# A change to a kernel

A Trainium2 kernel in raw Bass. Each change is traced through the code before it is run; then its result is given, and at the end why.

## The inputs

From the reference program:

~~~python
D_MODEL = 1024
BATCH = 1
SEQ = 1024
DEPTH = 1
DEC_BATCH = 8
DEC_SEQ = 1
PAST_LEN = 2048
PAGE_SIZE = 128
HEAD_DIM = 64
A_HEADS = 8
KV_HEADS = 2
GROUP = A_HEADS // KV_HEADS
CMP_STRIDE = 16
CMP_LEN = 2 * CMP_STRIDE
SEL_BLOCK = 64
N_SELECT = 16
WINDOW = 512
Q_BLOCK = 128
ATTN_SCALE = HEAD_DIM ** -0.5
B_HEADS = 8
B_DK = 128
B_DV = 64
HGRN_CHUNK = 32
D_FF = 4 * D_MODEL
DEEPNORM_ALPHA = (2.0 * DEPTH) ** 0.25
DEEPNORM_BETA = (8.0 * DEPTH) ** -0.25
LN_EPS = 1e-5
NEG = -1e30
FORCE = 1e6
Q_A = A_HEADS * HEAD_DIM
KV_A = 2 * KV_HEADS * HEAD_DIM
GATE_A = 3 * A_HEADS
Q_B = B_HEADS * B_DK
F_B = B_HEADS * B_DK
I_B = B_HEADS * B_DV
G_B = B_HEADS * B_DV
MERGE = 2 * D_MODEL
SPLITS = (Q_A, KV_A, KV_A, KV_A, GATE_A, Q_B, F_B, I_B, G_B, MERGE)
D_IN = Q_A + 3 * KV_A + GATE_A + Q_B + F_B + I_B + G_B + MERGE
kernel_name = 'nsa_hgrn2_deepnorm_hybrid_step'
~~~

## The kernel

This version passes the check below. Parts that the changes do not touch are left out, as marked.

~~~python
from contextlib import ExitStack
import numpy as np
import concourse.bass as bass
from concourse import mybir
F32 = mybir.dt.float32
F32R = mybir.dt.float32r
BF16 = mybir.dt.bfloat16
I32 = mybir.dt.int32
U32 = mybir.dt.uint32
ALU = mybir.AluOpType
ACT = mybir.ActivationFunctionType
AX = mybir.AxisListType
P = 128
D = 1024
KD = D // P
SEQ = 1024
NQ = SEQ // P
NB = 8
T = SEQ + NB
HD = 64
GROUPS = 2
PAGES = 16
PAST = 2048
STRIDE = 16
NCMP_P = SEQ // STRIDE
NCMP_S = PAST // STRIDE
CMP_LEN = 32
WINDOW = 512
# ... lines 29 to 32 left out
DV = 64
CH = 32
NCH = SEQ // CH
F_FF = 4096
NEG = -1e30
# ... lines 38 to 40 left out
NROW = NB * 8
# ... lines 42 to 44 left out
def constants():
# ... lines 46 to 55 left out
    end = STRIDE * n + CMP_LEN - 1
# ... lines 57 to 63 left out
    b = np.arange(NBLK_S)
# ... lines 65 to 67 left out
    put("ownT", (row[None, :] // 8 == np.arange(NB)[:, None]).astype(np.float32))
    put("headsel", (row[:, None] % 8 == np.arange(8)[None, :]).astype(np.float32))
    put("pagespread", (p[None, :] // 8 == np.arange(PAGES)[:, None]).astype(np.float32))
    put("own", (row[:, None] // 8 == np.arange(NB)[None, :]).astype(np.float32))
    put("rowb", np.repeat(np.eye(NB)[:, :, None], P, axis=2))
    put("half", np.stack([2.0 * (p % 8), 2.0 * (p % 8) + 1], axis=1))
    at, out = 0, []
    for name, a in parts.items():
        CONSTS[name] = (at, a.shape[1])
        at += a.shape[1]
        out.append(a)
    return np.concatenate(out, axis=1)
def positions():
    end = STRIDE * np.arange(NCMP_P) + CMP_LEN - 1
    return np.concatenate([np.arange(SEQ), end, end]).astype(np.float32)[None, :]
RANK_C, RANK_J = 8, 5
RANK_TABLE = {}
def block_order():
    p, row = np.arange(P), np.arange(NROW)
    chunk, pair = p // 16, p % 16
    b = np.arange(RANK_C * RANK_J)
    own = RANK_J * chunk[:, None] + np.arange(RANK_J)[None, :]
    forced = (b == 0) | (b == NBLK_S - 1) | (b == NBLK_S - 2)
    spread = np.zeros((P, P))
    spread[0:NROW] = row[:, None] // 4 == pair[None, :]
    parts = {"before": b[None, None, 0:NBLK_S] < own[:, :, None],
             "gsum": spread,
             "gspread": row[None, :] // 4 == pair[:, None],
             "mine": chunk[:, None] == np.arange(RANK_C)[None, :],
             "free": np.broadcast_to(np.where(forced | (b >= NBLK_S), 0.0, 1.0), (P, RANK_C * RANK_J)),
             "forced": np.broadcast_to(np.where(forced, FORCE, 0.0), (P, RANK_C * RANK_J))}
    at, out = 0, []
# ... lines 100 to 104 left out
    return np.ascontiguousarray(np.concatenate(out, axis=1))
def decode_biases():
# ... lines 107 to 111 left out
    cmp = np.where(c < NCMP_S - 1, slope[:, None] * (STRIDE * c + CMP_LEN - 1 - PAST), NEG)
    zero = np.zeros((NROW, 1))
    return np.concatenate([sel.reshape(NROW, -1), zero, win.reshape(NROW, -1), zero, cmp], axis=1).astype(np.float32)
class Steps:
    def __init__(self, eng, sem):
        self.eng, self.sem, self.n = eng, sem, 0
    def __call__(self, ins):
        ins.then_inc(self.sem, 1)
        self.n += 1
        self.eng.wait_ge(self.sem, self.n)
def hybrid_step(nc, x_p, x_s, c_cmp, c_sel, c_win, state, table, w_in, cmp_w, cmp_pos, lb_logits, norm_g,
                w_br_a, w_br_b, w_out, ln1_g, ln1_b, w_up, w_down, ln2_g, ln2_b, consts, kpos, dbias, before_d,
                y_p, y_s_out, cmp_p, sel_p, win_p, hg_p, cmp_s, sel_s, win_s, hg_s):
    with ExitStack() as ctx:
        def sb(name, shape, dt=F32):
# ... lines 127 to 132 left out
        def const(name, rows=P):
            at, n = CONSTS[name]
            return K[0:rows, at:at + n]
        ident = const("ident")
        at, n = CONSTS["cmpmask"]
        masks = sb("masks", [P, at + n], BF16)
        def mask(name, i=0, n=P):
            at = CONSTS[name][0] + i * n
            return masks[:, at:at + n]
# ... lines 142 to 148 left out
        WR = 4
        wring_at = (nc.sbuf_base + 31) // 32 * 32
        wring = sb("wring", [P, WR, KD, P])
        ARENA = 32328
        arena_at = (nc.sbuf_base + 31) // 32 * 32
        arena = sb("arena", [P, ARENA])
        PS = ctx.enter_context(nc.psum_tensor("PS", [P, 8, 512], F32))
        xh_kept = nc.dram_tensor("x_high_kept", [P, KD * T], F32).ap().rearrange("p (k t) -> p k t", k=KD)
        vd_kept = nc.dram_tensor("v_decode_kept", [NB, HG * DV], F32).ap()
        aT_kept = nc.dram_tensor("attn_kept", [P, 4 * SEQ], F32).ap().rearrange("p (j t) -> p j t", j=4)
        def rounded(name, base, at, *dims):
            assert base + 4 * (at + int(np.prod(dims))) <= arena_at + 4 * ARENA
            return nc.alloc_sbuf_tensor_at(name, [P, *dims], F32R, offset=base + 4 * at)
        def view(at, *dims, rows=P):
            n = int(np.prod(dims))
            assert at + n <= ARENA, (at, n)
            v = arena[0:rows, at:at + n]
            names = "abcd"[:len(dims)]
            if len(dims) > 1:
                v = v.rearrange(f"p ({' '.join(names)}) -> p {' '.join(names)}",
                                **{names[i]: dims[i] for i in range(1, len(dims))})
            return v
# ... lines 171 to 178 left out
        qrows = arena[:, o:o + NB * (NROW + 8)].rearrange("p (b c) -> p b c", b=NB)[:, :, 0:8]
# ... lines 180 to 183 left out
        tabi = view(o, NB, rows=PAGES).bitcast(I32); o += NB
        tabf = view(o, NB, rows=PAGES); o += NB
        o_kept = o = (o + 7) // 8 * 8
        hA = view(o, 10, T); o += 10 * T
        o_x = o
        o_k1 = o; o += 2 * SEQ
        pr = view(o, 4 * 512); o += 4 * 512
        PT = [view(o + 1024 * i, 2, 512) for i in range(3)]; o += 3 * 1024
        o = o_x + KD * T + 2 * KD * P
        o_cw = o
# ... lines 194 to 202 stand in the diff
        hG = view(o_kept + 3 * T, T, rows=24)
        posrow = arena[64:65, o_kept + 3 * T:o_kept + 3 * T + SEQ]
        cmpT = view(o_kept + 2 * T, 4, NCMP_P, rows=HD)
        cmpK = view(o_kept + 2 * T + 4 * NCMP_P, 4, NCMP_P, rows=HD)
        def probs(j, c0, n):
            return pr[:, 512 * first_bank(j) + c0:512 * first_bank(j) + c0 + n]
        xhA = rounded("x_high_att", arena_at, o_x, KD, T)
# ... lines 210 to 220 stand in the diff
        c_in, mk_act = sem("consts_loaded"), sem("masks_ready")
        x_in = [sem(f"x_in{i}") for i in range(3)]
        xt_ps, xt_act, xt_dve = sem("xt_turned"), sem("xt_copied_act"), sem("xt_copied_dve")
        w_in_s = [sem(f"w_loaded{i}") for i in range(WR)]
# ... lines 225 to 231 left out
        cp_ps, cp_act, cp_dve = sem("cmp_parts_ready"), sem("cmp_copied_and_k_high"), sem("cmp_steps_dve")
        kc_dve = sem("compressed_k_low")
        ka_act, ka_dve, ka_pool, pos_in = sem("k_high_staged"), sem("k_low_staged"), sem("positions_staged"), sem("positions_loaded")
# ... lines 235 to 256 left out
        def job(j):
            pair, i, wc, two = j // 32, j // 4 % NQ, j // 2 % 2, j % 2
            return 2 * pair + two, i, wc
        def blocks(j):
            h, i, wc = job(j)
# ... lines 262 to 278 left out
        def first_bank(j):
            return bank_at[j] % 4
# ... lines 281 to 299 left out
        K_HIGH_JOBS = (10, 14, 26, 30)
        SPARE = (0, 1, 3, 12, 13, 15)
        K_LOW_JOBS = [j for j in range(12, 64) if j % 16 in SPARE][:16]
        DECODE_Q_JOBS = [j for j in range(64, 112) if j % 16 in SPARE][:12]
        NSEL, NWIN = PAST + 1, WINDOW + 1
# ... lines 305 to 311 stand in the diff
        def keys_act(m):
            return NB + m + 1 + sum(x <= m for x in BOTH_ACT)
        def keys_dve(m):
            return m + 1 - sum(x <= m for x in BOTH_ACT)
        P_win = view(o, NWIN, rows=NROW); o += NWIN
        P_cmp = view(o, NCMP_S, rows=NROW); o += NCMP_S
        P_sel = view(o, NSEL, rows=NROW)
        o += NSEL
        cmpbias = view(o, NCMP_S, rows=NROW); o += NCMP_S
        kcd = view(o, NB, NCMP_S); o += NB * NCMP_S
        vcd = view(o, NB, P); o += NB * P
        g64 = view(o, 24, rows=NROW); o += 24
        grow = view(o, 4, rows=NROW); o += 4
        dsm = view(o, 32, rows=NROW); o += 32
# ... lines 326 to 330 left out
        vct = view(o + 4608, 2, NCMP_S)
# ... lines 332 to 399 left out
        at, n = CONSTS["causal"][0], NB * DV
# ... lines 401 to 511 left out
        BRANCH_PARTS = [(0, 0, 3, high_k, 0), (0, 3, 4, high_w, 0), (1, 0, 2, high_w, 1), (1, 2, 4, high_m, 0)]
# ... lines 513 to 517 left out
        def part_high(x, ci):
            _, k0, k1, tile, at = BRANCH_PARTS[x]
            c0, cn = CHUNKS[ci]
            return tile[:, at:at + k1 - k0, c0:c0 + cn]
        def part_of(pair, x, ci):
            ab, k0, k1, _, _ = BRANCH_PARTS[x]
# ... lines 524 to 535 left out
        NG = F_FF // (2 * P)
        NS = NG - 2
# ... lines 538 to 641 left out
        def _(sp):
# ... lines 643 to 760 left out
            for g in range(NG):
# ... lines 762 to 771 left out
                rows = w_down[0, 2 * P * g:2 * P * (g + 1), :]
# ... lines 773 to 786 left out
            for half in range(2):
                sp.wait_ge(y_s, len(SHARED) + half + 1)
                cols = slice(512 * half, 512 * (half + 1))
                sp.dma_start(y_p[0, P * (NQ - 1):SEQ, cols], x1[:, NQ - 1, cols]).then_inc(y_out, 16)
            sp.wait_ge(y_out, 16 * (NQ + 2))
        def split_product(pe, out, wh, wlow, xh, xlow, start=True, stop=True):
            tiles = len(wh)
# ... lines 794 to 806 left out
        def split_high(act, n, dst):
            m = units[n][2]
            act.wait_ge(w_in_s[n % WR], 32 * (n // WR + 1))
            act.activation(dst[:, :, 0:m], wring[:, n % WR, :, 0:m], ACT.Copy).then_inc(wh_act, 1)
# ... lines 811 to 848 left out
        def _(pe):
# ... lines 850 to 861 left out
            def first_unit(ci, half):
                c0, cn = CHUNKS[ci]
                tiles = range(4 * half, 4 * half + 4)
# ... lines 865 to 912 left out
            def kv_turn(t):
# ... lines 914 to 925 left out
                pe.transpose(PS[0:n, bank + 1, 256:280], hG[0:24, P * t:P * t + n], ident[0:24, 0:24]).then_inc(kt_ps, 1)
# ... lines 927 to 939 left out
            def scores(j):
                h, i, wc = job(j)
# ... lines 942 to 944 left out
                if j % 64 == 0:
                    pe.wait_ge(ka_act, (2, 6)[h // 4])
                    pe.wait_ge(ka_dve, (4, 20)[h // 4])
                    pe.wait_ge(ka_pool, (2, 5)[h // 4])
# ... lines 949 to 952 left out
                if j == 2:
                    pe.wait_ge(cp_act, 2)
                    pe.wait_ge(kc_dve, 2)
                    pe.wait_ge(ka_pool, 3)
                if held_by(j) >= 0:
                    pe.wait_ge(e_act, exps(held_by(j)))
                qa, qb = q1[h % 2][:, P * i:P * (i + 1)], q2[h % 2][0:65, P * i:P * (i + 1)]
                g = h // 4
                if not wc:
                    spans = [(0, g, k0, min(512, P * (i + 1) - k0), k0) for k0 in range(0, P * (i + 1), 512)]
                else:
# ... lines 964 to 983 stand in the diff
            def turn(j, gi):
                h, i, wc = job(j)
                if gi == 0:
                    pe.wait_ge(e_act, exps(j))
# ... lines 988 to 994 left out
                for b, (br, k0, n, col) in enumerate(groups(j)[gi]):
                    mm = pe.transpose(PS[0:n, 4 + turned % 2, P * b:P * (b + 1)], probs(j, col, n), ident)
                mm.then_inc(t_ps, 1)
            def pv(n):
                h, i, wc = job(2 * n)
# ... lines 1000 to 1005 left out
                for b, (br, k0, r, col) in enumerate(bl):
# ... lines 1007 to 1011 left out
                    for two in range(2):
                        c = P * ((br + 1) % 3)
                        mm = pe.matmul(PS[HD * two:HD * (two + 1), 6 + i % 2, c:c + P], v[0:r, :],
                                       PT[(2 * n + two) % 3][0:r, b // 4, P * (b % 4):P * (b % 4 + 1)],
                                       start=(wc == 0 and b == 0), stop=(br == 2 or b == len(bl) - 1 - wc),
                                       skip_group_check=True)
# ... lines 1018 to 1023 left out
            def turn_sum(n):
                pe.wait_ge(os_dve, 2 * n + 2)
                pe.transpose(PS[:, 6 + n % 2, 3 * P:4 * P], out_sum(n), ident).then_inc(ot_ps, 1)
# ... lines 1027 to 1095 left out
            def cmp_v_turn(b):
                pe.wait_ge(kv_d, b + 1)
                pe.transpose(PS[:, 4 + 2 * (b % 2), 256:384], vct[:, b % 2, :], ident).then_inc(vc_ps, 1)
# ... lines 1099 to 1129 left out
            for m in range(16):
# ... lines 1131 to 1141 left out
                if m == 3:
                    pe.wait_ge(pc_dve, 1)
                    pe.matmul(PS[:, 7, 0:NCMP_S], ranking("gsum")[0:NROW, :], P_cmp, start=True, stop=True).then_inc(rk_ps, 1)
                if m in (7, 8):
                    pe.wait_ge(rank_s, 1)
                    blocked = mask16[:, :, :, :].rearrange("p c j f -> p (c j f)")[:, 0:4 * (NBLK_S - 1)]
                    for s in range(2):
                        mm = pe.matmul(PS[NROW * s:NROW * (s + 1), 2 + (m - 7), :], spread16[:, :],
                                       blocked.unsqueeze(1).to_broadcast([P, 4, P]), start=False, stop=(m == 7),
                                       skip_group_check=True)
# ... lines 1152 to 1171 left out
            def decode_v(b, step):
                cols = slice(8 * b, 8 * b + 8)
# ... lines 1174 to 1182 left out
            for i, step in enumerate(order):
# ... lines 1184 to 1192 left out
                for q in range(2):
                    for c in range(4):
                        w, v = decode_v(4 * q + c, step)
                        mm = pe.matmul(PS[32 * c:32 * c + 8, 5 + q, 0:P], w, v, start=(i == 0), stop=(i == 22),
                                       skip_group_check=True)
# ... lines 1198 to 1314 left out
            def merge_gate(s, ab, h=None):
# ... lines 1316 to 1320 left out
                high = whM[:, 2 * (i % 2) + ab] if i else whH[:, n % 2]
# ... lines 1322 to 1403 left out
            for p, t in enumerate(LN_ORDER):
# ... lines 1405 to 1408 left out
                def split(out, k, half, start=False, stop=False):
                    cols = slice(512 * half, 512 * (half + 1))
# ... lines 1411 to 1466 left out
            def down_decode(g):
                pe.wait_ge(wd_in[g % 2], 16 * (g // 2 + 1))
                pe.wait_ge(sqd_dve, 2 * (g + 1))
                for c in range(4):
                    j, half = c // 2, c % 2
                    rows = wd_raw[:, c, :] if g < NS else wdn[:, g % 2, j, 512 * half:512 * (half + 1)]
# ... lines 1473 to 1487 left out
            def down_last():
                for e, (t, gs) in enumerate(LAST):
# ... lines 1490 to 1493 left out
                    for half in range(2):
                        d, cols = last_sum(e, half), slice(512 * half, 512 * (half + 1))
                        pe.wait_ge(dn_dve, d - 2)
                        split_product(pe, PS[:, 5 + d % 3, :], [hidden_last[g % 2][2][:, j, tk] for g, j in gj],
                                      [hidden_last[g % 2][1][:, j, tk] for g, j in gj], [down_high(g, j)[:, cols] for g, j in gj],
                                      [down_low(g, j)[:, cols] for g, j in gj]).then_inc(dn_ps, 1)
# ... lines 1500 to 1511 left out
        def _(act):
            for t in range(NQ + 1):
# ... lines 1514 to 1516 left out
                for half in range(2):
                    act.wait_ge(xt_ps, 2 * t + half + 1)
                    act.activation(xhA[:, 4 * half:4 * half + 4, P * t:P * t + n],
                                   PS[:, 4 + 2 * (t % 2) + half, :].rearrange("p (j n) -> p j n", j=4)[:, :, 0:n], ACT.Copy
                                   ).then_inc(xt_act, 1)
            split_high(act, 1, whA[:, 1])
            def unit_copy(n):
                v, c, m, dst, fn = units[n]
                for ci, (c0, cn) in enumerate(CHUNKS):
                    act.wait_ge(u_ps, 3 * n + ci + 1)
                    act.activation(dst[0:m, c0:c0 + cn], unit_out(3 * n + ci, m, cn), fn).then_inc(u_act, 1)
            def stage_q(n, parts=range(4)):
                cols = slice(512 * (n % 2), 512 * (n % 2 + 1))
                for p in parts:
                    two = p // 2
                    if n >= 2 and p == 0:
                        act.wait_ge(ss_ps, 16 * (n - 1))
                    q = hA[HD * two:HD * (two + 1), n // 2, cols]
# ... lines 1535 to 1541 stand in the diff
                    act.wait_ge(u_ps, 3 * n)
                    split_high(act, n + 1, whA[:, (n + 1) % 2])
                if n == 2:
                    act.wait_ge(pos_in, 4 * 16)
                    act.activation(masks[:, :], K[:, 0:masks.shape[1]], ACT.Copy).then_inc(mk_act, 1)
                if n == 3:
                    act.wait_ge(cp_ps, 1)
                    act.activation(cmpT.rearrange("p (c g) n -> p g c n", c=2),
                                   PS[HD:P, 4:6, 0:2 * NCMP_P].rearrange("p g (c n) -> p g c n", c=2), ACT.Copy
# ... lines 1551 to 1557 stand in the diff
                    for br in range(2):
                        stage_k(0, br, slice(0, SEQ))
                if n == 9:
                    act.wait_ge(kc_dve, 2)
                    act.wait_ge(cp_ps, 3)
                if n == NU_ATT - 1:
# ... lines 1564 to 1566 left out
                    act.activation(small[:, 63:64], ident[:, 0:1], ACT.Exp)
                    act.wait_ge(ka_pool, 3)
                unit_copy(n)
            def exp(j):
                h, i, wc = job(j)
# ... lines 1572 to 1588 left out
            def parts(n):
# ... lines 1590 to 1593 left out
                act.activation(out_parts(n), PS[:, 6 + n % 2, 0:3 * P], ACT.Copy).then_inc(o_act, 1)
            def out(n):
                pair, i = n // NQ, n % NQ
                act.wait_ge(ot_ps, 2 * n + 2)
                act.activation(aT[:, pair, P * i:P * (i + 1)], PS[:, 6 + i % 2, 3 * P:4 * P], ACT.Copy).then_inc(o_act, 1)
# ... lines 1599 to 1601 left out
            for j in range(NJ):
# ... lines 1603 to 1608 left out
                for e, (r, c0, c1) in enumerate(ev):
                    ins = act.activation(PT[j % 3][0:r, 0, c0:c1], PS[0:r, 4 + first_group[j] % 2, c0:c1], ACT.Copy)
                    if e == len(ev) - 1:
                        ins.then_inc(t_act, 1)
# ... lines 1613 to 1623 left out
            def part1(b):
# ... lines 1625 to 1627 left out
                act.activation(tmp1, PS[HD:P, 4 + 2 * (b % 2):6 + 2 * (b % 2), 0:256].rearrange(
                    "p c (g n) -> p c g n", g=2), ACT.Copy).then_inc(kv_a, 1)
            for b in range(NB):
# ... lines 1631 to 1633 left out
                act.activation(ktd[:, b % 2, :], PS[:, 4 + b % 2, :], ACT.Copy).then_inc(d_act, 1)
                if b == 1:
                    out(NOUT - 1)
            for n in range(16):
# ... lines 1638 to 1640 left out
                for s in range(2):
# ... lines 1642 to 1644 left out
                    for g in range(2):
                        act.activation(xt_of(n, 0, s, g), PS[HD * g:HD * (g + 1), s, :].rearrange("p (q n) -> p q n", q=4),
                                       ACT.Copy).then_inc(cx_act, 1)
# ... lines 1648 to 1650 left out
            for m in range(16):
# ... lines 1652 to 1655 left out
                act.activation(ksel[m % 2][:, 0, :], PS[:, 4, :], ACT.Copy).then_inc(d_act, 1)
                if m in BOTH_ACT:
                    act.wait_ge(d_ps, D_SEL + 2 * m + 2)
                    act.activation(ksel[m % 2][:, 1, :], PS[:, 5, :], ACT.Copy).then_inc(d_act, 1)
# ... lines 1660 to 1667 left out
            act.activation(ptdv[:, 8:16, :], PS[:, 4, :].rearrange("p (a n) -> p a n", a=8), ACT.Copy).then_inc(ts_act, 1)
# ... lines 1669 to 1758 left out
            def branch_weights_high(i):
# ... lines 1760 to 1762 left out
                for ab in range(2):
                    ins = act.activation(wbr_high[ab][:, :, :], wring[:, n % WR, 4 * ab:4 * ab + 4, :], ACT.Copy)
# ... lines 1765 to 1769 left out
            for s in range(3, NM):
# ... lines 1771 to 1777 left out
                if s == NM - 4:
                    act.wait_ge(wo_in[1], 16)
                    for k in range(4, 7):
                        act.activation(out_high(k), wo[:, k], ACT.Copy).then_inc(wh_act, 1)
# ... lines 1782 to 1784 left out
            def mix_high(p):
                act.activation(xl[mixed(p)], mT[mixed(p)], ACT.Copy).then_inc(uh_act, 1)
# ... lines 1787 to 1792 left out
            for k in range(4):
                act.activation(out_high(k), wo[:, k], ACT.Copy).then_inc(wh_act, 1)
            act.wait_ge(g_ps, products_done(NM - 1))
            act.activation(out_high(7), wo[:, 7], ACT.Copy).then_inc(wh_act, 1)
# ... lines 1797 to 1829 left out
            def parts_high(g, p):
                act.wait_ge(l2_g, 4 * (4 * g + p + 1))
                act.activation(hp_high[p][:, :, :], hp_raw[p][:, 1:8, :], ACT.Copy).then_inc(uh_act, 1)
            def quarters_high(g):
# ... lines 1834 to 1836 left out
                act.activation(wp_high[:, 0:3, :], wd_raw[:, 1:4, :], ACT.Copy).then_inc(wdh_act, 1)
            def sums_high(g, two):
                act.wait_ge(y_g, 4 * g + 2 * (two + 1))
                act.activation(wp_high[:, 3 + 2 * two:5 + 2 * two, :], ws_raw[:, 2 * two:2 * two + 2, :], ACT.Copy).then_inc(wdh_act, 1)
# ... lines 1841 to 1843 left out
            def hidden_high(i):
                act.wait_ge(sq_dve, 4 * NS + i - 2 * NS + 1)
                act.wait_ge(dn_ps, product(NS, 0, 0))
                raw, _, high = hidden_last[i // 2 % 2]
                act.activation(high[:, i % 2, 0:SEQ], raw[:, i % 2, 0:SEQ], ACT.Copy).then_inc(uh_act, 1)
# ... lines 1849 to 1876 left out
            act.activation(wdh[:, :, :], wdn[:, NS % 2], ACT.Copy).then_inc(wdh_act, 1)
# ... lines 1878 to 1880 left out
            for j in range(2):
                ins = act.activation(wdhL[j][:, :], wdn[:, (NG - 1) % 2, j], ACT.Copy)
            ins.then_inc(wdh_act, 1)
# ... lines 1884 to 1887 left out
            for p, t in enumerate(LN2_ORDER):
# ... lines 1889 to 1892 left out
                if p < NQ:
                    act.activation(rstd2[0:n, t, 2:3], mv2[0:n, t, 0:1], ACT.Copy, scale=-1.0).then_inc(ln_r, 1)
                    act.wait_ge(ln_r, at + 2)
                    act.wait_ge(l2_f, p + 1)
                    act.activation(rstd2[0:n, t, 2:3], rstd2[0:n, t, 2:3], ACT.Copy, scale=rstd2[0:n, t, 1:2]).then_inc(ln_r, 1)
# ... lines 1898 to 1904 left out
        def _(dve):
            for t in range(NQ + 1):
# ... lines 1907 to 1909 left out
                for half in range(2):
                    dve.wait_ge(xt_act, 2 * t + half + 1)
                    s = (slice(None), slice(4 * half, 4 * half + 4), slice(P * t, P * t + n))
                    dve.tensor_tensor(xl[s], PS[:, 4 + 2 * (t % 2) + half, :].rearrange("p (j n) -> p j n", j=4)[:, :, 0:n],
                                      xhA[s].bitcast(F32), ALU.subtract).then_inc(xt_dve, 1)
# ... lines 1915 to 1926 left out
            dve.wait_ge(cp_act, 1)
            dve.wait_ge(cp_ps, 2)
            cps(dve.tensor_copy(cb[:, 0:2], PS[0:HD, 6, 0:2]))
            cps(dve.memset(cmpK[:, :, :], 0.0))
            for c in range(2):
                s = slice(2 * c, 2 * c + 2)
                ins = dve.scalar_tensor_tensor(
                    out=cmpK[:, s, 0:NCMP_P - 1],
                    in0=PS[0:HD, 4:6, c * NCMP_P:(c + 1) * NCMP_P - 1],
                    scalar=cb[0:HD, c:c + 1], in1=cmpT[:, s, 1:NCMP_P], op0=ALU.add, op1=ALU.add)
                if c:
                    cps(ins)
# ... lines 1939 to 1947 stand in the diff
                dve.wait_ge(kt_ps, 2 * t + 1)
                if t < NQ:
                    if t >= 2:
                        dve.wait_ge(kv_out[t % 2], stored(t - 2))
# ... lines 1952 to 1962 left out
            for n in range(8, NU_ATT):
                split_low(dve, n, n, whA[:, n % 2])
                for t in range(3 * (n - 8), 3 * (n - 7)):
                    kv_copy(t)
# ... lines 1967 to 1985 stand in the diff
                for p in parts:
                    two = p // 2
                    if p % 2 == 0:
                        if n >= 2 and p == 0:
                            dve.wait_ge(ss_ps, 16 * (n - 1))
                        dve.tensor_scalar(q2[two][64:65, cols], const("fresh")[64:65, cols], 0.0, 2.0 ** -(2 * (n // 2) + two + 1),
                                          ALU.mult, ALU.add).then_inc(q_row, 1)
                    else:
                        dve.wait_ge(q_s, 4 * n + 2 * two + 1)
                        at, to = slice(HD * two, HD * (two + 1)), slice(HD * (1 - two), HD * (2 - two))
                        dve.scalar_tensor_tensor(out=q1[two][to, cols], in0=hA[at, n // 2, cols], scalar=HD ** -0.5,
                                                 in1=q1[two][at, cols].bitcast(F32), op0=ALU.mult, op1=ALU.subtract
# ... lines 1998 to 2003 left out
            def mark(ins):
                ins.then_inc(dch, 1)
                steps.n += 1
            ds = Steps(dve, dst2)
# ... lines 2008 to 2022 left out
            def maxima(j):
                h, i, wc = job(j)
# ... lines 2025 to 2028 left out
                if wc:
                    c0 = blocks(j)[-1][3]
                    ins = dve.tensor_reduce(nm[:, 1:2], sc[:, c0:c0 + NCMP_P], AX.X, ALU.max, negate=True)
# ... lines 2032 to 2054 left out
            def second(j):
# ... lines 2056 to 2061 left out
                for e, (r, c0, c1) in enumerate(ev):
                    ins = dve.tensor_copy(PT[j % 3][0:r, 1, c0:c1], PS[0:r, 4 + (first_group[j] + 1) % 2, c0:c1])
                    if e == len(ev) - 1:
                        ins.then_inc(t_dve, 1)
# ... lines 2066 to 2084 left out
            ds(dve.tensor_tensor(g64, PS[0:NROW, 7, 64:88],
                                 const("headsel", NROW).unsqueeze(2).to_broadcast([NROW, 8, 3]), ALU.mult))
            ds(dve.tensor_tensor(pnew, PS[0:NROW, 7, 0:2 * NB].rearrange("p (s b) -> p s b", s=2),
                                 const("own", NROW).unsqueeze(1).to_broadcast([NROW, 2, NB]), ALU.mult))
            dve.tensor_reduce(dsm[:, 16:18], pnew, AX.X, ALU.add).then_inc(nw_dve, 1)
# ... lines 2090 to 2100 stand in the diff
            wn(dve.tensor_reduce(dsm[:, 2:3], P_win, AX.X, ALU.max, negate=True))
            def window_probs():
                dve.wait_ge(wx_act, 1)
                ds(dve.reciprocal(dsm[:, 9:10], dsm[:, 5:6]))
                ds(dve.tensor_tensor(dsm[:, 11:12], dsm[:, 9:10], grow[:, 2:3], ALU.mult))
# ... lines 2106 to 2108 left out
            def blocks_of(b):
# ... lines 2110 to 2112 left out
                for c in range(2):
                    for g in range(2):
                        dst = kcd[:, b, :] if c == 0 else vct[:, b % 2, :]
                        ins = dve.scalar_tensor_tensor(
# ... lines 2117 to 2119 left out
                ins.then_inc(kv_d, 1)
# ... lines 2121 to 2165 left out
            def rank():
                ds(dve.tensor_tensor(rk2, rk2, ranking("before").rearrange("p (j b) -> p j b", j=RANK_J), ALU.mult))
# ... lines 2168 to 2170 left out
                for c in range(RANK_C):
                    ins = dve.tensor_scalar(mask16[:, c, :, :], mask5.unsqueeze(2).to_broadcast([P, RANK_J, 4]),
                                            mine[:, c:c + 1], None, ALU.mult)
                ins.then_inc(rank_s, 1)
# ... lines 2175 to 2177 left out
            def add_scores(half):
# ... lines 2179 to 2181 left out
                for s in range(2):
                    cols = P_sel[:, 1024 * half + 512 * s:1024 * half + 512 * (s + 1)]
                    ins = dve.tensor_tensor(cols, cols, PS[NROW * s:NROW * (s + 1), 2 + half, :], ALU.add)
# ... lines 2185 to 2227 left out
            for cols in (slice(0, 1024), slice(1024, NSEL)):
                dve.tensor_scalar(P_sel[:, cols], P_sel[:, cols], dsm[:, 10:11], None, ALU.mult).then_inc(sl_dve, 1)
# ... lines 2230 to 2322 left out
            for h in range(HG):
# ... lines 2324 to 2327 left out
                for s in (2, 3):
                    i = wstep(h, s)
                    dve.wait_ge(w_ps, i + 1)
                    for j in range(4):
                        ins = dve.copy_predicated(atm[:, 4 * (s - 2) + j, :], maskb, PS[:, 3 + i % 5, P * j:P * (j + 1)])
# ... lines 2333 to 2523 left out
            def hidden_low(i):
                raw, low, high = hidden_last[i // 2 % 2]
# ... lines 2526 to 2553 left out
            def add_product(g, p, m):
# ... lines 2555 to 2562 left out
                if m == 6:
                    y = x1[:, t, :].rearrange("p (h n) -> p h n", h=2)
                    ins = dve.tensor_tensor(y, y, sums.unsqueeze(1).to_broadcast([P, 2, 512]), ALU.add)
                else:
                    y = x1[:, t, 512 * half:512 * (half + 1)]
                    ins = dve.tensor_tensor(y, y, sums, ALU.subtract if m == 4 else ALU.add)
                ins.then_inc(dn_dve, 1)
# ... lines 2570 to 2572 left out
            def weight_sums(g):
# ... lines 2574 to 2577 left out
                dve.tensor_tensor(w[:, 0, :], wd_raw[:, 0, :], wd_raw[:, 1, :], ALU.subtract).then_inc(y_g, 1)
                dve.wait_ge(y_g, n + 1)
                dve.tensor_tensor(w[:, 1, :], wd_raw[:, 2, :], w[:, 0, :], ALU.subtract).then_inc(y_g, 1)
                dve.wait_ge(y_g, n + 2)
                dve.tensor_tensor(w[:, 2, :], w[:, 1, :], wd_raw[:, 3, :], ALU.subtract).then_inc(y_g, 1)
                dve.tensor_tensor(w[:, 3, :], wd_raw[:, 2, :], wd_raw[:, 0, :], ALU.subtract).then_inc(y_g, 1)
            def last_weights_low():
                dve.wait_ge(wdh_act, 3 * NS + 2)
                dve.wait_ge(dn_ps, product(NS, 0, 0))
                for j in range(2):
                    ins = dve.tensor_tensor(down_low(NG - 1, j), wdn[:, (NG - 1) % 2, j], wdhL[j][:, :].bitcast(F32), ALU.subtract)
                ins.then_inc(wdl_dve, 1)
# ... lines 2590 to 2630 left out
            for i in (F_FF // P - 2, F_FF // P - 1):
                square_decode(i)
                if i == F_FF // P - 2:
                    dve.wait_ge(wdh_act, 3 * NS + 1)
                    dve.wait_ge(dd_ps, NS + 1)
                    dve.tensor_tensor(wdl[:, NS % 2], wdn[:, NS % 2], wdh[:, :, :].bitcast(F32), ALU.subtract).then_inc(wdl_dve, 1)
# ... lines 2637 to 2676 left out
        def _(pool):
            def store(t):
                rows = slice(P * t, P * (t + 1))
                pool.wait_ge(kt_dve, 5 * (t + 1))
                pool.dma_start(cmp_p[0, 0, rows].rearrange("p c g d -> p (c g d)"), stage[:, t % 2, 0:256]
                               ).then_inc(kv_out[t % 2], 16)
                pool.dma_start(sel_p[0, 0, rows, 0].rearrange("p g d -> p (g d)"), stage[:, t % 2, 256:384]
                               ).then_inc(kv_out[t % 2], 16)
                if t >= NQ // 2:
                    rows = slice(P * t - WINDOW, P * (t + 1) - WINDOW)
                    pool.dma_start(win_p[0, 0, rows, 0].rearrange("p g d -> p (g d)"), stage[:, t % 2, 384:512]
                                   ).then_inc(kv_out[t % 2], 16)
            for t in range(NQ - 2):
                store(t)
            pool.wait_ge(pos_in, 4 * 16)
# ... lines 2692 to 2698 stand in the diff
                           ).then_inc(kv_out[0], 16)
            pool.dma_start(win_p[0, 0].rearrange("(t p) c g d -> p t c (g d)", p=P)[:, :, 1, :], kvV[:, NQ // 2:NQ, P:2 * P]
                           ).then_inc(kv_out[0], 16)
            pool.wait_ge(kt_dve, 5 * NQ + 3)
            for i, dst in enumerate((cmp_s, sel_s)):
# ... lines 2704 to 2707 left out
            pool.wait_ge(ka_dve, 20)
            pool.wait_ge(ka_pool, 2)
            for br in range(2):
                pool.tensor_copy(k2[br][1][64:65, :], k2[br][0][64:65, :].bitcast(F32)).then_inc(ka_pool, 1)
            pool.wait_ge(ix_s, 2)
            def load_page(n):
                src = (c_cmp if n < 16 else c_sel)[0].rearrange("n (r l) c g d -> (n r) (l c g d)", l=8)
                b, half = (n // 2, n % 2) if n < 16 else selected(n - 16)
                last = page_before(n)
                if n == 0:
                    pool.wait_ge(kept_out, 16)
                    pool.wait_ge(u_act, 3 * NU_ATT)
                    pool.wait_ge(ka_pool, 5)
# ... lines 2721 to 2727 left out
                elif last < 16:
                    pool.wait_ge(d_ps, D_CMP + 4 * (last + 1))
                else:
                    pool.wait_ge(d_ps, D_SEL + 2 * (last - 15))
                    pool.wait_ge(v_s, last - 15)
# ... lines 2733 to 2757 left out
            def load_state(h):
                pool.dma_start(sth, state[0, :, h].rearrange("b k v -> k b v")).then_inc(st_in, 16)
                for half in range(2):
                    rows = vd_kept[4 * half:4 * (half + 1), DV * h:DV * (h + 1)].unsqueeze(0).to_broadcast([P, 4, DV])
                    pool.dma_start(vdh[half], rows).then_inc(st_in, 16)
# ... lines 2763 to 2788 left out
            def hidden_sums(g, p):
                pool.wait_ge(sq_dve, 4 * g + p + 1)
                h, n = hp_raw[p], 4 * (4 * g + p)
                pool.tensor_tensor(h[:, 5, :], h[:, 1, :], h[:, 0, :], ALU.subtract).then_inc(l2_g, 1)
                pool.tensor_tensor(h[:, 4, :], h[:, 0, :], h[:, 2, :], ALU.add).then_inc(l2_g, 1)
                pool.wait_ge(l2_g, n + 1)
                pool.tensor_tensor(h[:, 6, :], h[:, 2, :], h[:, 5, :], ALU.subtract).then_inc(l2_g, 1)
                pool.wait_ge(l2_g, n + 3)
                pool.tensor_tensor(h[:, 7, :], h[:, 3, :], h[:, 6, :], ALU.subtract).then_inc(l2_g, 1)
# ... lines 2798 to 2802 left out
            for p, t in enumerate(LN2_ORDER[:NQ]):
                pool.wait_ge(ln_r, norm_start(p) + 4)
                cols = gpsimd_columns(p)
                y = x1[0:toks(t), t, cols]
                pool.tensor_tensor(y, y, lng[0:toks(t), 0, cols], ALU.mult).then_inc(l2_g, 1)
                pool.wait_ge(l2_g, 16 * NS + p + 1)
                pool.tensor_tensor(y, y, lng[0:toks(t), 1, cols], ALU.add).then_inc(y_g, 1)
# ... lines 2810 to 2815 left out
def kernel(**inputs):
# ... lines 2817 to 2823 left out
    for name, a in given.items():
        arrays[f"in_{name}"] = a
        args.append(nc.dram_tensor(f"in_{name}", a.shape, mybir.dt.from_np(a.dtype), kind="ExternalInput").ap())
    for i, shape in enumerate(_OUTS):
        args.append(nc.dram_tensor(f"out_{i}", shape, F32, kind="ExternalOutput").ap())
# ... lines 2829 to 2831 left out
~~~

## The check

Each version is built for the chip and then run in the instruction-level simulator with its race detector on. The run must end, and the outputs must be finite and agree with the reference within bounds. A version can fail by a data race, a semaphore race, a deadlock, NaN or inf, wrong values, a read of memory that it has not written, or a refusal by the build. The simulator fills memory that was never written with NaN and refuses most reads of bytes that still belong to an earlier tile.

## Change 1, to the kernel above

~~~diff
--- before.py
+++ after.py
@@ -194,9 +194,10 @@
         cw64 = view(o, 2, STRIDE, P)
         xs = view(o, 3, D)
         o += 2 * STRIDE * P
+        o_kc = o; o += 8 * NCMP_P
         kvV = view(o, NQ, 256); o += NQ * 256
         stage = view(o, 2, 512); o += 2 * 512
-        o_kc = o; o += 4 * NCMP_P
+        assert o + 2 * HD <= ARENA
         vcN = view(o, 2, HD, rows=NCMP_P)
         poscmp = arena[64:65, o:o + 2 * NCMP_P]
         o += 2 * HD
@@ -210,11 +211,18 @@
         xl = rounded("x_low", xT_at, 0, KD, T)
         whA = rounded("w_high_att", arena_at, o_x + KD * T, 2, KD, P)
         wl = rounded("w_low", wring_at, 0, WR, KD, P)
-        k1 = [rounded("k_high_twice0", arena_at, o_cw, 2, SEQ), rounded("k_high_twice1", arena_at, o_k1, 2, SEQ)]
-        k2 = [[rounded(f"k_low{br}{g}", arena_at, o_kept + tile * T, SEQ) for g, tile in enumerate(tiles)]
-              for br, tiles in enumerate(((7, 6), (9, 8)))]
-        kc1 = rounded("kc_high_twice", arena_at, o_kc, 2, NCMP_P)
-        kc2 = rounded("kc_low", arena_at, o_kc + 2 * NCMP_P, 2, NCMP_P)
+        kw_at = [[o_cw + SEQ, o_k1 + SEQ], [o_kept + 9 * T, o_x + 2 * SEQ + 5 * 1024]]
+        kc_at = [[o_kc + 2 * NCMP_P * (2 * low + g) for g in range(2)] for low in range(2)]
+        kw = [[rounded(("k_high_window", "k_low_window")[low] + str(g), arena_at, kw_at[low][g], kc_at[low][g] + 2 * NCMP_P - kw_at[low][g])
+               for g in range(2)] for low in range(2)]
+        k1 = [[rounded(f"k_high_twice{g}", arena_at, (o_cw, o_k1)[g], SEQ), kw[0][g][:, 0:SEQ]] for g in range(2)]
+        k2 = [[rounded(f"k_low{g}", arena_at, o_kept + (7, 6)[g] * T, SEQ) for g in range(2)], [kw[1][g][:, 0:SEQ] for g in range(2)]]
+        kc1, kc2 = [[kw[low][g][:, kc_at[low][g] - kw_at[low][g]:kc_at[low][g] - kw_at[low][g] + 2 * NCMP_P] for g in range(2)]
+                    for low in range(2)]
+        def window_and_compressed(low, g, k0):
+            tensor = kw[low][g]
+            return bass.AP(tensor, k0, [[tensor.shape[1], 65 if low else P], [kc_at[low][g] - kw_at[low][g] - k0, 2], [1, P]])
+        WITH_CMP = (0, 2, 4, 5, 6, 7)
         q1 = [rounded(f"q_high_low{two}", arena_at, o_cw + 2 * SEQ + SEQ * two, SEQ) for two in range(2)]
         q2 = [rounded(f"q_high{two}", arena_at, o_kept + (5 - two) * T, SEQ) for two in range(2)]
         ph = sem("phase_done")
@@ -305,7 +313,7 @@
         o = o_kept
         raw = view(o, 2, 8 * 256); o += 2 * 8 * 256
         raww = view(o - 4096, NB, 4, P)
-        raw_seventh = view(o_x + 2 * SEQ + 5 * 1024, 1024)
+        raw_seventh = view(o_kept + 8 * T, 1024)
         ktd = view(o, 2, 512); o += 1024
         ksel = [ktd, view((NQ + 1) * 24 + 1024, 2, 512)]
         BOTH_ACT = range(4, 8)
@@ -964,20 +972,32 @@
                     lo, n = P * max(0, i - 4), P * min(i + 1, 5)
                     spans = [(1, g, lo + k0, min(512, n - k0), k0) for k0 in range(0, n, 512)]
                 n = spans[-1][3] + spans[-1][4]
+                joined = wc and i in WITH_CMP
+                if joined:
+                    br, g, k0, last, col = spans.pop()
+                    if last > P:
+                        spans.append((br, g, k0, last - P, col))
+                    k_last, at = k0 + last - P, col + last - P
                 adds = [(n - P, mask("causal"))] + ([(0, mask("winlow"))] if wc and i >= 4 else [])
                 for br, g, k0, n, col in spans:
                     out = PS[:, first_bank(j) + col // 512, col % 512:col % 512 + n]
-                    pe.matmul(out, qa, k1[g][:, br, k0:k0 + n], start=True, stop=False)
+                    pe.matmul(out, qa, k1[g][br][:, k0:k0 + n], start=True, stop=False)
                     mine = [(c, m) for c, m in adds if col <= c < col + n]
                     mm = pe.matmul(out, qb, k2[br][g][0:65, k0:k0 + n], start=False, stop=True)
                     for c, m in mine:
                         mm = pe.matmul(PS[:, first_bank(j) + c // 512, c % 512:c % 512 + P], mask("ident"), m, start=False,
                                        stop=True, skip_group_check=True)
+                if joined:
+                    out = PS[:, first_bank(j) + at // 512, at % 512:at % 512 + 2 * P].rearrange("p (b n) -> p b n", b=2)
+                    pe.matmul(out, qa, window_and_compressed(0, g, k_last), start=True, stop=False, skip_group_check=True)
+                    pe.matmul(out, qb, window_and_compressed(1, g, k_last), start=False, stop=True, skip_group_check=True)
+                    pe.matmul(out[:, 0, :], mask("ident"), mask("causal"), start=False, stop=True, skip_group_check=True)
                 if wc:
                     col = blocks(j)[-1][3]
                     cmp = PS[:, first_bank(j) + col // 512, col % 512:col % 512 + NCMP_P]
-                    pe.matmul(cmp, qa, kc1[:, g, :], start=True, stop=False)
-                    mm = pe.matmul(cmp, qb, kc2[0:65, g, :], start=False, stop=True)
+                    if not joined:
+                        pe.matmul(cmp, qa, kc1[g][:, 0:NCMP_P], start=True, stop=False)
+                        pe.matmul(cmp, qb, kc2[g][0:65, 0:NCMP_P], start=False, stop=True)
                     mm = pe.matmul(cmp, mask("ident"), mask("cmpmask", i, NCMP_P), start=False, stop=True,
                                    skip_group_check=True)
                 mm.then_inc(ss_ps, 1)
@@ -1535,7 +1555,7 @@
                     dst = q2[two][0:HD, cols] if p % 2 else q1[two][HD * two:HD * (two + 1), cols]
                     act.activation(dst, q, ACT.Copy, scale=HD ** -0.5).then_inc(q_s, 1)
             def stage_k(g, br, cols):
-                act.activation(k1[g][0:HD, br, cols], hA[HD * g:HD * (g + 1), 6 + 2 * br, cols], ACT.Copy
+                act.activation(k1[g][br][0:HD, cols], hA[HD * g:HD * (g + 1), 6 + 2 * br, cols], ACT.Copy
                                ).then_inc(ka_act, 1)
             for n in range(NU_ATT):
                 if 1 <= n < NU_ATT - 1:
@@ -1551,7 +1571,9 @@
                                    ).then_inc(cp_act, 1)
                 if n == 5:
                     act.wait_ge(cp_dve, 3)
-                    act.activation(kc1[0:HD, :, :], cmpK[:, 0:2, :], ACT.Copy).then_inc(cp_act, 1)
+                    for g in range(2):
+                        ins = act.activation(kc1[g][0:HD].rearrange("p (b n) -> p b n", b=2), cmpK[:, g:g + 2, :], ACT.Copy)
+                    ins.then_inc(cp_act, 1)
                 if n == 6:
                     act.wait_ge(cp_ps, 2)
                     act.wait_ge(u_act, 3 * 5)
@@ -1939,9 +1961,14 @@
             split_low(dve, 6, 6, whA[:, 0])
             dve.wait_ge(cp_ps, 3)
             cps(dve.tensor_copy(vcN, PS[0:NCMP_P, 7, 0:P].rearrange("p (g e) -> p g e", g=2)))
-            dve.tensor_copy(kc1[HD:P, :, :], cmpK[:, 0:2, :]).then_inc(kc_dve, 1)
+            for g in range(2):
+                ins = dve.tensor_copy(kc1[g][HD:P].rearrange("p (b n) -> p b n", b=2), cmpK[:, g:g + 2, :])
+            ins.then_inc(kc_dve, 1)
             dve.wait_ge(cp_act, 2)
-            dve.tensor_tensor(kc2[0:HD, :, :], cmpK[:, 0:2, :], kc1[0:HD, :, :].bitcast(F32), ALU.subtract).then_inc(kc_dve, 1)
+            for g in range(2):
+                ins = dve.tensor_tensor(kc2[g][0:HD].rearrange("p (b n) -> p b n", b=2), cmpK[:, g:g + 2, :],
+                                        kc1[g][0:HD].rearrange("p (b n) -> p b n", b=2).bitcast(F32), ALU.subtract)
+            ins.then_inc(kc_dve, 1)
             def kv_copy(t):
                 n = toks(t)
                 one, two = PS[0:n, 4 + 2 * (t % 2), :], PS[0:n, 5 + 2 * (t % 2), :]
@@ -1967,19 +1994,19 @@
             def low_k_first():
                 for br in range(2):
                     k = hA[0:HD, 6 + 2 * br, 0:SEQ]
-                    dve.tensor_copy(k1[0][HD:P, br, :], k).then_inc(ka_dve, 1)
+                    dve.tensor_copy(k1[0][br][HD:P, :], k).then_inc(ka_dve, 1)
                     dve.wait_ge(ka_act, br + 1)
                     dve.wait_ge(ka_dve, 2 * br + 1)
-                    dve.tensor_tensor(k2[br][0][0:HD, :], k, k1[0][0:HD, br, :].bitcast(F32), ALU.subtract
+                    dve.tensor_tensor(k2[br][0][0:HD, :], k, k1[0][br][0:HD, :].bitcast(F32), ALU.subtract
                                       ).then_inc(ka_dve, 1)
             def low_k_second(p):
                 br, cols = p // 8, slice(256 * (p // 2 % 4), 256 * (p // 2 % 4 + 1))
                 k = hA[HD:P, 6 + 2 * br, cols]
                 if p % 2 == 0:
-                    dve.tensor_copy(k1[1][HD:P, br, cols], k).then_inc(ka_dve, 1)
+                    dve.tensor_copy(k1[1][br][HD:P, cols], k).then_inc(ka_dve, 1)
                 else:
                     dve.wait_ge(ka_dve, 4 + p)
-                    dve.tensor_tensor(k2[br][1][0:HD, cols], k, k1[1][HD:P, br, cols].bitcast(F32), ALU.subtract
+                    dve.tensor_tensor(k2[br][1][0:HD, cols], k, k1[1][br][HD:P, cols].bitcast(F32), ALU.subtract
                                       ).then_inc(ka_dve, 1)
             def slope_row(n, parts=range(4)):
                 cols = slice(512 * (n % 2), 512 * (n % 2 + 1))
@@ -2090,11 +2117,11 @@
             ds(dve.tensor_reduce(grow[:, 0:3], g64.rearrange("p (h c) -> p c h", c=3), AX.X, ALU.add))
             for i in range(2):
                 dve.wait_ge(kv_out[i], KV_ALL[i])
-            dve.memset(kcd[:, :, NCMP_S - 1:NCMP_S], 0.0)
-            ds(dve.memset(vct[:, :, NCMP_S - 1:NCMP_S], 0.0))
             wn = Steps(dve, ws_dve)
             dve.wait_ge(bias_in, 16)
             dve.wait_ge(sc_ps, NB)
+            dve.memset(kcd[:, :, NCMP_S - 1:NCMP_S], 0.0)
+            ds(dve.memset(vct[:, :, NCMP_S - 1:NCMP_S], 0.0))
             wn(dve.tensor_tensor(P_win[:, 0:WINDOW], P_win[:, 0:WINDOW], PS[0:NROW, 6, :], ALU.add))
             dve.wait_ge(nw_dve, 1)
             wn(dve.tensor_copy(P_win[:, WINDOW:NWIN], dsm[:, 17:18]))
@@ -2692,7 +2719,9 @@
             pool.wait_ge(kt_ps, 2 * (NQ + 1))
             for br in range(2):
                 pool.tensor_copy(k2[br][0][64:65, :], posrow).then_inc(ka_pool, 1)
-            pool.tensor_copy(kc2[64:65, :, :], poscmp.rearrange("a (g n) -> a g n", g=2)).then_inc(ka_pool, 1)
+            for g in range(2):
+                ins = pool.tensor_copy(kc2[g][64:65, :], poscmp)
+            ins.then_inc(ka_pool, 1)
             for t in range(NQ - 2, NQ):
                 store(t)
             pool.dma_start(sel_p[0, 0].rearrange("(t p) c g d -> p t c (g d)", p=P)[:, :, 1, :], kvV[:, :, 0:P]
~~~

### Trace

1. Hunks in order.
 - Layout: `o_kc` moves ahead of `kvV` and grows from 256 to 512 words; an assert is added.
 - `k1[g][1]`, `k2[1][g]`, `kc1`, `kc2` become slices of four long tensors `kw[low][g]`; `window_and_compressed` and `WITH_CMP` are new. `k2[1][1]` moves from hA tile 8 to `o_x + 2*SEQ + 5*1024`.
 - `raw_seventh` goes the other way, to `o_kept + 8*T`.
 - `scores`: the last window block and the compressed keys share matmuls (PS, `ss_ps`).
 - ACT: `stage_k` and the `kc1` copy (`ka_act`, `cp_act`).
 - DVE: `kc1`/`kc2` fills (`kc_dve`), then `low_k_*` renames (`ka_dve`).
 - DVE: the `kcd`/`vct` memsets move below `wait_ge(sc_ps, NB)`.
 - Pool: `poscmp` is copied twice (`ka_pool`).

2. Addresses, in words from `o_x`, with T=1032. `k1[1]` takes 0..2048, `pr` 2048..4096, the three PT tiles 4096..7168, `whA` 8256..10304. `o_cw`=10304, `q1` is 12352..14400, and `o_kc`=14400..14912. `kw_at[0]` is 11328 and 1024, so `k1[g][1]` keeps its old place. `kw_at[1]` is -1032 (tile 9, the old `k2[1][0]`) and 7168..8192, between PT and `whA`. The `kc_at` values are 14400, 14528, 14656 and 14784, 128 words each, disjoint and ending at 14912 where `kvV` starts. The total from `o_kept` to the end is 10320+14400+512+2048+1024+128=28432 words, leaving 3896 words below `o_kept`; the lines fixing `o_kept` are left out, so the sum cannot be formed.

3. Is the hand-built pattern legal? Dim 0 steps `tensor.shape[1]`, exactly one row, as the Trainium skill's SBUF page demands. The second block starts at k0 + (kc_at-kw_at-k0) = kc_at-kw_at, and 128 words from there end exactly at the tensor's row length. The longest row is `kw[1][0]`: 14656+128+1032=15816, and its step is at most 15688, under the 32768 that the page says fails. Legal and in bounds.

4. Spans by hand.
 - i=0: span (k0=0, 128, col 0) is popped, nothing remains; k_last=0, at=0, output 0..255.
 - i=2: n=384 is popped and a 256-column span is put back; k_last=256, at=256, output 256..511, inside the bank.
 - i=7: lo=384, spans 512+128; the 128 is popped, k0=896, k_last=896, at=512, output bank+1 columns 0..255.
 - i=1 and i=3 stay on the old path; i=3 would cross a bank at 384..639.
 `adds` uses n from before the pop, so causal sits at n-128, outside the remaining span, and the joined branch adds it once. For i>=4 `winlow` at c=0 still falls in the 512 span. `mm` is always set by the `cmpmask` matmul.

5. Does the joined `start=True` spoil the first span for i=2? It clears bits over the bank, not data, and that span has received both its products by then. The causal and `cmpmask` matmuls then accumulate onto columns whose bits the joined matmul set. The compressed column `blocks(j)[-1][3]` should equal at+128; `blocks` is partly left out, but the old scheme places the window at 0..n and the compressed block last. Columns at+192..at+255 get unwanted scores, within the same bank, and `maxima` reads only `c0:c0+NCMP_P` of that block.

6. Contents of `kc`. `cmpK` index is 2*c+g by `s = slice(2 * c, 2 * c + 2)`. `cmpK[:, g:g+2]` therefore puts K of group g in the first 64 columns, and K1 or V0 in the others. Those are written before `cp_dve` 3 (memset, then both c), with column 63 zero, so the extra columns are finite. Row 64 comes from `poscmp`, 128 columns of `end, end`. Source and destination are both [1,128].

7. Counts. ACT issues two copies with one `cp_act` increment on the second; DVE does likewise for each `kc_dve`. Both engines are strict FIFO. Pool has one increment on the second `poscmp` copy. The Trainium skill's GPSIMD page warns that the Q7 cores are unsynchronised, but both copies are on partition 64, hence core 4, whose queue is FIFO. `ka_pool` stays 2, 3, 5. The first joined job is j=2 (wc=1), exactly where PE waits `cp_act` 2, `kc_dve` 2, `ka_pool` 3. At j=64 the waits 6, 20, 5 cover group 1. The later overwrite of `cmpK` by unit 9 is held by `act.wait_ge(kc_dve, 2)`.

8. New home of `k2[1][1]`, o_x+7168..8192. Is `xhA` still live there? Its first low write is p=9, at job `K_LOW_JOBS[9]`=32. `pr` and `k1[1]` already overwrite the same `xhA` from the first exps, and DVE at job 32 follows scores that waited on `e_act` of earlier jobs. So whatever frees `xhA` for `pr` also precedes this write. At the far end, the previous tenant `raw_seventh` sat there until the decode window work, so any other writer of those words already came after attention.

9. New home of `raw_seventh`, 8256..9280 from `o_kept`. Decode offsets: ktd ends 5120, P_win 5633, P_cmp 5761, P_sel 7810, cmpbias 7938, kcd 8962, vcd 9986. So it overlaps `kcd` and `vcd`, and misses the bias buffers and `g64`. Could the memset of `kcd` column 127 (word 8321, for instance) hit unread data? The old position preceded the window scores; the new one follows `dve.wait_ge(sc_ps, NB)`, all eight window scores. The `blocks_of` writes come later on DVE, and `vcd` follows `kv_d`.

10. Is tile 8 free when `raw_seventh` is loaded? Readers of tile 8 are `stage_k` and `low_k_*`, as far as printed. Pool waits `ka_dve` 20 and then `ka_pool` 5 before page 0, so these DVE readers are done. The last low step runs at job 48, past `K_HIGH_JOBS` 30, and the `e_act` chain orders ACT. The load itself and its queue are left out; if it is on Pool after that point it is ordered. No printed line shows it earlier.

11. Does the moved memset block anything? `sc_ps` comes from PE window scores fed by ACT `ktd` copies; no printed line makes them need the `kcd` or `vct` memset. `ds` keeps its order of increments, and `blocks_of` follows in program order. No cycle shows.

12. Weighing: no certain fault. The riskiest new access is `raw_seventh` on tile 8 over `kcd`, closed behind by `dve.wait_ge(sc_ps, NB)` and ahead, as far as printed, by the Pool waits on `ka_dve` 20 and `ka_pool` 5. What stays open is its unseen load, where a data race would be the failure. The forecast is a pass.

Verdict before the run: it passes the check (chance of passing: 77 in 100).

### Result

The version passed the check. It also gave the right result on a Trainium2 chip.

## Why change 1 passed

A near version read memory that it had not written, or went out of bounds:

~~~text
RuntimeError: Attempt to read data for sbuf tensor keys_rounded_61 (id: 26) accessed memory that's potentially conflicting with
  - k_high_twice0_53 (line 161, 
~~~

From that version to this one (the hunks that bear on the fault; 4 others are left out):

~~~diff
--- before.py
+++ after.py
@@ -212,16 +212,15 @@
         whA = rounded("w_high_att", arena_at, o_x + KD * T, 2, KD, P)
         wl = rounded("w_low", wring_at, 0, WR, KD, P)
-        k1 = [rounded("k_high_twice0", arena_at, o_cw, 2, SEQ), rounded("k_high_twice1", arena_at, o_k1, 2, SEQ)]
-        k2 = [[rounded(f"k_low{br}{g}", arena_at, o_kept + tile * T, SEQ) for g, tile in enumerate(tiles)]
-              for br, tiles in enumerate(((7, 6), (9, 8)))]
-        kc1 = rounded("kc_high_twice", arena_at, o_kc, 3, NCMP_P)
-        kc2 = rounded("kc_low", arena_at, o_kc + 3 * NCMP_P, 3, NCMP_P)
-        keys = nc.alloc_sbuf_tensor_at("keys_rounded", [P, ARENA], F32R, offset=arena_at)
-        def with_compressed(rows, at, kc):
-            return bass.AP(keys, at, [[ARENA, rows], [kc - at, 2], [1, P]])
-        def k_high_at(g, k0):
-            return (o_cw, o_k1)[g] + SEQ + k0
-        def k_low_at(g, k0):
-            return o_kept + (9, 8)[g] * T + k0
+        kw_at = [[o_cw + SEQ, o_k1 + SEQ], [o_kept + 9 * T, o_x + 2 * SEQ + 5 * 1024]]
+        kc_at = [[o_kc + 2 * NCMP_P * (2 * low + g) for g in range(2)] for low in range(2)]
+        kw = [[rounded(("k_high_window", "k_low_window")[low] + str(g), arena_at, kw_at[low][g], kc_at[low][g] + 2 * NCMP_P - kw_at[low][g])
+               for g in range(2)] for low in range(2)]
+        k1 = [[rounded(f"k_high_twice{g}", arena_at, (o_cw, o_k1)[g], SEQ), kw[0][g][:, 0:SEQ]] for g in range(2)]
+        k2 = [[rounded(f"k_low{g}", arena_at, o_kept + (7, 6)[g] * T, SEQ) for g in range(2)], [kw[1][g][:, 0:SEQ] for g in range(2)]]
+        kc1, kc2 = [[kw[low][g][:, kc_at[low][g] - kw_at[low][g]:kc_at[low][g] - kw_at[low][g] + 2 * NCMP_P] for g in range(2)]
+                    for low in range(2)]
+        def window_and_compressed(low, g, k0):
+            tensor = kw[low][g]
+            return bass.AP(tensor, k0, [[tensor.shape[1], 65 if low else P], [kc_at[low][g] - kw_at[low][g] - k0, 2], [1, P]])
         WITH_CMP = (0, 2, 4, 5, 6, 7)
         q1 = [rounded(f"q_high_low{two}", arena_at, o_cw + 2 * SEQ + SEQ * two, SEQ) for two in range(2)]
@@ -979,12 +978,9 @@
                     if last > P:
                         spans.append((br, g, k0, last - P, col))
-                    k0, col = k0 + last - P, col + last - P
-                    out = PS[:, first_bank(j) + col // 512, col % 512:col % 512 + 2 * P]
-                    tail = (out, with_compressed(P, k_high_at(g, k0), o_kc + NCMP_P * g),
-                            with_compressed(65, k_low_at(g, k0), o_kc + NCMP_P * (3 + g)))
+                    k_last, at = k0 + last - P, col + last - P
                 adds = [(n - P, mask("causal"))] + ([(0, mask("winlow"))] if wc and i >= 4 else [])
                 for br, g, k0, n, col in spans:
                     out = PS[:, first_bank(j) + col // 512, col % 512:col % 512 + n]
-                    pe.matmul(out, qa, k1[g][:, br, k0:k0 + n], start=True, stop=False)
+                    pe.matmul(out, qa, k1[g][br][:, k0:k0 + n], start=True, stop=False)
                     mine = [(c, m) for c, m in adds if col <= c < col + n]
                     mm = pe.matmul(out, qb, k2[br][g][0:65, k0:k0 + n], start=False, stop=True)
@@ -993,15 +989,14 @@
                                        stop=True, skip_group_check=True)
                 if joined:
-                    out, high, low = tail
-                    pe.matmul(out.rearrange("p (b n) -> p b n", b=2), qa, high, start=True, stop=False)
-                    pe.matmul(out.rearrange("p (b n) -> p b n", b=2), qb, low, start=False, stop=True)
-                    c, m = adds[0]
-                    pe.matmul(out[:, 0:P], mask("ident"), m, start=False, stop=True, skip_group_check=True)
+                    out = PS[:, first_bank(j) + at // 512, at % 512:at % 512 + 2 * P].rearrange("p (b n) -> p b n", b=2)
+                    pe.matmul(out, qa, window_and_compressed(0, g, k_last), start=True, stop=False, skip_group_check=True)
+                    pe.matmul(out, qb, window_and_compressed(1, g, k_last), start=False, stop=True, skip_group_check=True)
+                    pe.matmul(out[:, 0, :], mask("ident"), mask("causal"), start=False, stop=True, skip_group_check=True)
                 if wc:
                     col = blocks(j)[-1][3]
                     cmp = PS[:, first_bank(j) + col // 512, col % 512:col % 512 + NCMP_P]
                     if not joined:
-                        pe.matmul(cmp, qa, kc1[:, g, 0:NCMP_P], start=True, stop=False)
-                        pe.matmul(cmp, qb, kc2[0:65, g, 0:NCMP_P], start=False, stop=True)
+                        pe.matmul(cmp, qa, kc1[g][:, 0:NCMP_P], start=True, stop=False)
+                        pe.matmul(cmp, qb, kc2[g][0:65, 0:NCMP_P], start=False, stop=True)
                     mm = pe.matmul(cmp, mask("ident"), mask("cmpmask", i, NCMP_P), start=False, stop=True,
                                    skip_group_check=True)
@@ -1561,5 +1556,5 @@
                     act.activation(dst, q, ACT.Copy, scale=HD ** -0.5).then_inc(q_s, 1)
             def stage_k(g, br, cols):
-                act.activation(k1[g][0:HD, br, cols], hA[HD * g:HD * (g + 1), 6 + 2 * br, cols], ACT.Copy
+                act.activation(k1[g][br][0:HD, cols], hA[HD * g:HD * (g + 1), 6 + 2 * br, cols], ACT.Copy
                                ).then_inc(ka_act, 1)
             for n in range(NU_ATT):
@@ -1577,5 +1572,7 @@
                 if n == 5:
                     act.wait_ge(cp_dve, 3)
-                    act.activation(kc1[0:HD, :, :], cmpK[:, 0:3, :], ACT.Copy).then_inc(cp_act, 1)
+                    for g in range(2):
+                        ins = act.activation(kc1[g][0:HD].rearrange("p (b n) -> p b n", b=2), cmpK[:, g:g + 2, :], ACT.Copy)
+                    ins.then_inc(cp_act, 1)
                 if n == 6:
                     act.wait_ge(cp_ps, 2)
@@ -1965,7 +1962,12 @@
             dve.wait_ge(cp_ps, 3)
             cps(dve.tensor_copy(vcN, PS[0:NCMP_P, 7, 0:P].rearrange("p (g e) -> p g e", g=2)))
-            dve.tensor_copy(kc1[HD:P, :, :], cmpK[:, 0:3, :]).then_inc(kc_dve, 1)
+            for g in range(2):
+                ins = dve.tensor_copy(kc1[g][HD:P].rearrange("p (b n) -> p b n", b=2), cmpK[:, g:g + 2, :])
+            ins.then_inc(kc_dve, 1)
             dve.wait_ge(cp_act, 2)
-            dve.tensor_tensor(kc2[0:HD, :, :], cmpK[:, 0:3, :], kc1[0:HD, :, :].bitcast(F32), ALU.subtract).then_inc(kc_dve, 1)
+            for g in range(2):
+                ins = dve.tensor_tensor(kc2[g][0:HD].rearrange("p (b n) -> p b n", b=2), cmpK[:, g:g + 2, :],
+                                        kc1[g][0:HD].rearrange("p (b n) -> p b n", b=2).bitcast(F32), ALU.subtract)
+            ins.then_inc(kc_dve, 1)
             def kv_copy(t):
                 n = toks(t)
@@ -1993,8 +1995,8 @@
                 for br in range(2):
                     k = hA[0:HD, 6 + 2 * br, 0:SEQ]
-                    dve.tensor_copy(k1[0][HD:P, br, :], k).then_inc(ka_dve, 1)
+                    dve.tensor_copy(k1[0][br][HD:P, :], k).then_inc(ka_dve, 1)
                     dve.wait_ge(ka_act, br + 1)
                     dve.wait_ge(ka_dve, 2 * br + 1)
-                    dve.tensor_tensor(k2[br][0][0:HD, :], k, k1[0][0:HD, br, :].bitcast(F32), ALU.subtract
+                    dve.tensor_tensor(k2[br][0][0:HD, :], k, k1[0][br][0:HD, :].bitcast(F32), ALU.subtract
                                       ).then_inc(ka_dve, 1)
             def low_k_second(p):
@@ -2002,8 +2004,8 @@
                 k = hA[HD:P, 6 + 2 * br, cols]
                 if p % 2 == 0:
-                    dve.tensor_copy(k1[1][HD:P, br, cols], k).then_inc(ka_dve, 1)
+                    dve.tensor_copy(k1[1][br][HD:P, cols], k).then_inc(ka_dve, 1)
                 else:
                     dve.wait_ge(ka_dve, 4 + p)
-                    dve.tensor_tensor(k2[br][1][0:HD, cols], k, k1[1][HD:P, br, cols].bitcast(F32), ALU.subtract
+                    dve.tensor_tensor(k2[br][1][0:HD, cols], k, k1[1][br][HD:P, cols].bitcast(F32), ALU.subtract
                                       ).then_inc(ka_dve, 1)
             def slope_row(n, parts=range(4)):
@@ -2718,5 +2720,7 @@
             for br in range(2):
                 pool.tensor_copy(k2[br][0][64:65, :], posrow).then_inc(ka_pool, 1)
-            pool.tensor_copy(kc2[64:65, :, :], poscmp.rearrange("a (g n) -> a g n", g=3)).then_inc(ka_pool, 1)
+            for g in range(2):
+                ins = pool.tensor_copy(kc2[g][64:65, :], poscmp)
+            ins.then_inc(ka_pool, 1)
             for t in range(NQ - 2, NQ):
                 store(t)
~~~

The joined matmul could most easily break on the tensor name its operand carries. One pattern must reach two distant blocks, the last 128 window keys and the compressed keys, and the checker refuses most reads of bytes still held by another tile.

The near version took both blocks from `keys = nc.alloc_sbuf_tensor_at("keys_rounded", [P, ARENA], F32R, offset=arena_at)`, laid over the whole arena. Group 0's window keys were written as `k1[0]`, named `k_high_twice0`, and compressed keys as `kc1`. The run refused the read of `keys_rounded` as potentially conflicting with `k_high_twice0`; the read is likely the high operand of the first joined job, j=2. The rule comes from the check and this message.

Here `kw[0][g]` starts at the window keys and ends after group g's compressed keys. `k1[g][1]` and `kc1[g]` are slices of it, so `stage_k`, the `kc1` copies and the low-key writes fill the bytes that `return bass.AP(tensor, k0, ...` reads, under the same name. `kw[1][g]` does this for the low parts. The tensor's range also covers `q1`, but the pattern names two 128-word blocks only. Dim 0 steps `tensor.shape[1]`, one row, as the Trainium skill's SBUF page requires.

The near version on a chip: not run.

The trace in hindsight. Steps 3 to 7 carried the pass: the pattern's geometry, the joined spans, the contents and the counts. None asked under which tensor name the bytes are written and read, the near version's fault; step 12 ranked `raw_seventh` first instead.

Step 7 is false in "hence core 4": cores count from the operand's start partition, so a start at 64 gives core 0. Both copies start there, so they still share a core.

Steps resting on left-out lines: 5 (the compressed column that `blocks` gives), 7 (unit 9 overwriting `cmpK`), 8 (what frees `xhA`, and other writers of those words), 9 (the users of `raw_seventh`), 10 ("Readers of tile 8 are `stage_k` and `low_k_*`", with most of `kv_turn` left out, and the load) and 11 (no cycle). The pass settles these doubts for the checker's run.

To carry over. When a hand-built access pattern joins two separately placed SBUF blocks, check that both are written through the same tensor the pattern reads, and that its first dim steps exactly that tensor's row.
